# A change to a kernel

A Trainium2 kernel in raw Bass. Each change is traced through the code before it is run; then its result is given, and at the end why.

## The inputs

From the reference program:

~~~python
D_MODEL = 1024
BATCH = 1
SEQ = 512
DEPTH = 2
GRID_W = 64
CTX_LEN = 256
HEAD_DIM = 64
N_Q_HEADS = 8
N_KV_HEADS = 2
GQA_GROUP = N_Q_HEADS // N_KV_HEADS
ATTN_WIDTH = N_Q_HEADS * HEAD_DIM
KV_WIDTH = N_KV_HEADS * HEAD_DIM
CONV_GROUPS = 4
CONV_WIDTH = CONV_GROUPS * 64
CONV_K = 3
FOURIER_GROUPS = 4
FOURIER_GROUP_DIM = 64
FOURIER_WIDTH = FOURIER_GROUPS * FOURIER_GROUP_DIM
N_BRANCHES = 3
D_FF = 4 * D_MODEL
Q_BLOCK = 128
ROPE_THETA = 10000.0
ROPE_HALF = HEAD_DIM // 2
EPS = 1e-6
N_MOD = 6
OFF_B = 0
OFF_C = OFF_B + CONV_WIDTH
OFF_X = OFF_C + CONV_WIDTH
OFF_F = OFF_X + CONV_WIDTH
OFF_Q = OFF_F + FOURIER_WIDTH
OFF_K = OFF_Q + ATTN_WIDTH
OFF_V = OFF_K + KV_WIDTH
OFF_G = OFF_V + KV_WIDTH
IN_WIDTH = OFF_G + N_BRANCHES * D_MODEL
N_EVEN = (DEPTH + 1) // 2
N_ODD = DEPTH // 2
CONF_WIDTH = D_MODEL // 2
CONF_KERNEL = 31
LRU_WIDTH = D_MODEL // 2
LRU_HEADS = 8
LRU_HEAD_DIM = LRU_WIDTH // LRU_HEADS
LRU_CONV = 4
LRU_C = 8.0
AB_OUT = CONF_WIDTH + LRU_WIDTH
def setup_inputs(seed=0):
    out = dict(first_inputs(seed))
    for name, value in second_inputs(seed + 1).items():
        if name != "x":
            out[name + "_2"] = value
    return out
def setup_inputs(seed=0):
    import zlib
    import numpy as np
    out = dict(_drawn_inputs(seed))
    spreads = {}
    factors = {'ctx': 2.874,
     'g_q': 8.0,
     'g_k': 8.0,
     'conf_ln_b_2': 3.896,
     'lru_b_a_2': 22.341,
     'lru_b_x_2': 8.0}
    for name, (base, spread) in spreads.items():
        noise = np.random.default_rng([zlib.crc32(name.encode()), seed]).standard_normal(out[name].shape)
        drawn = base * np.exp(spread * noise) if base else spread * noise
        out[name] = __import__('jax').numpy.asarray(drawn.astype(out[name].dtype))
    for name, factor in factors.items():
        out[name] = (out[name] * factor).astype(out[name].dtype)
    return out
~~~

## The kernel

This version passes the check below. Parts that the changes do not touch are left out, as marked.

~~~python
from contextlib import ExitStack
import numpy as np
import concourse.bass as bass
from concourse import mybir
F32 = mybir.dt.float32
F32R = mybir.dt.float32r
ALU = mybir.AluOpType
ACT = mybir.ActivationFunctionType
AX_X = mybir.AxisListType.X
P = 128
D = 1024
KB = D // P
SEQ = 512
CTX = 256
DEPTH = 2
HEAD = 64
N_HEADS = 8
N_MOD = 6
# ... lines 19 to 27 left out
Z_B, Z_C, Z_X, Z_F, Z_Q, Z_K = 0, 2, 4, 6, 8, 12
# ... lines 29 to 31 left out
MOD_STEPS = tuple((i, k, s) for i in range(N_MOD) for k in range(KB) for s in range(2 if i < 2 else 1))
MOD_AT = tuple(u for u in range(60) for _ in range(2 if u % 16 == 4 else 1))
MOD_BUFFERS = 3
assert len(MOD_STEPS) == len(MOD_AT)
def mod_last(i, k):
    return max(n for n, (a, b, _) in enumerate(MOD_STEPS) if (a, b) == (i, k))
SHIFT = 96
FRONT = (Z_F, Z_F + 1, Z_K, Z_Q, "dft", Z_Q + 1, "mix", Z_Q + 2, Z_Q + 3,
         Z_C, Z_X, Z_B, Z_C + 1, Z_X + 1, Z_B + 1, Z_K + 1)
HEAD_BLOCKS = (Z_K, Z_Q, Z_Q + 1, Z_Q + 2, Z_Q + 3)
M_ORDER = (6, 7, 0, 1, 2, 3, 4, 5)
CONF_WIDTH = 31
QK_ORDER = (0, 4, 1, 5, 2, 6, 3, 7)
WARM, WARM_MIXED, WARM_POST = (4, 2, 8), (0, 2, 11), (2, 2, 11)
PE_TAPS = tuple(range(1, 17))
DVE_TAPS = (0,) + tuple(range(17, CONF_WIDTH))
# ... lines 48 to 53 stand in the diff
def mix_tiles(stream):
    return 2 if stream == "main" else 1
def fill_tiles(layer, stream):
    of, g0, n = HALF_GROUPS[layer, stream]
    out = []
    for i in range(16):
        out.append(("gate", i))
        for g in range(g0 + n * i // 16, g0 + n * (i + 1) // 16):
            out += [("mod", 2 * g), ("mod", 2 * g + 1)]
        if i % 4 == 3:
            out.append(("branch", i // 4))
    return out
def vector_columns():
    cols, at = {}, 0
    for name, n in (
        ("c", 8), ("c_ctx", 8), ("b_mod0", 48), ("b_mod1", 48),
# ... lines 70 to 80 left out
VCOL, N_VCOL = vector_columns()
def plan():
    steps, at = [], 0
    def add(kind, n, layer=0, stream="main"):
# ... lines 85 to 99 left out
    add("mod", FIRST)
# ... lines 101 to 120 left out
def stream_tiles(w):
# ... lines 122 to 146 left out
    def fill(layer, stream):
        w_in, of = w["w_in"][layer], HALF_GROUPS[layer, stream][0]
        for kind, i in fill_tiles(layer, stream):
            if kind == "gate":
                cols(w_in, 14 * P + i % 2 * D + M_ORDER[i // 2] * P, 1)
            elif kind == "mod":
# ... lines 153 to 175 left out
    for kind, layer, stream, at in plan()[0]:
        assert at == len(out), (kind, at, len(out))
        if kind == "mod":
# ... lines 179 to 237 left out
    for i in range(N_MOD):
# ... lines 239 to 241 left out
def vector_table(w):
    t = np.zeros((P, N_VCOL), np.float32)
    def put(name, v):
        at, n = VCOL[name]
# ... lines 246 to 289 left out
class Counts:
    def __init__(self):
        self.n, self.i, self.per, self.at = {}, None, {}, {}
    def now(self, sem, more=0):
        n = self.n.get(id(sem), 0) + more
        if self.i is not None and id(sem) in self.per:
            return self.i * self.per[id(sem)] + n
        assert self.i is None or n - more == self.at.get(id(sem), 0), "a count that changes in a loop"
        return n
    def next(self, sem, n=1):
        self.n[id(sem)] = self.n.get(id(sem), 0) + n
        return self.now(sem)
# ... lines 302 to 310 left out
def build(nc, ws, vecs, mats, ropes, x_in, ctx_in, bv_in, out, upto=None):
# ... lines 312 to 315 left out
    with ExitStack() as stack:
# ... lines 317 to 332 left out
        vec = sb("vec", [P, N_VCOL])
        mat = sb("mat", [P, 4 * P])
        mod = sb("mod", [P, DEPTH, N_MOD * KB, 2])
# ... lines 336 to 355 left out
        banks = stack.enter_context(nc.psum_tensor("bank4", [P, 4, SEQ], F32))
        bank = [banks[:, i, :] for i in range(4)]
# ... lines 358 to 378 left out
        def v(name, i=0):
            return vec[:, VCOL[name][0] + i:VCOL[name][0] + i + 1]
# ... lines 381 to 392 left out
        ss_ready = sem("ss_ready")
        root_ready = sem("root_ready")
# ... lines 395 to 494 left out
        s_mod_read = sem("mod_weights_used")
        s_chunk_sum = sem("mod_products_summed")
# ... lines 497 to 536 left out
        def ctx_shift(k):
            return mod[:, 1, k:k + 1, 1:2].rearrange("p a b -> p (a b)")
# ... lines 539 to 546 left out
        def gate_out(i):
            m, branch = M_ORDER[i // 2], i % 2
            return scr[:, m % 2, :] if branch else z[:, m, :]
        def attn_gate(m):
            return z[:, 12 + m if m < 4 else 4 + m, :]
        class Fill:
            def __init__(self, layer, stream, first, shares):
# ... lines 554 to 561 left out
                for t, (kind, i) in enumerate(self.tiles):
                    if kind != "mod" or i % 2 == 0:
                        self.job.append(len(self.reader))
                        for _ in range(4 if kind == "branch" else 1):
                            job("dve" if kind == "branch" else "act")
# ... lines 567 to 572 left out
                    if kind == "mod" and i % 2:
# ... lines 574 to 576 left out
                cost = {"gate": 8 * 3 * self.T, "branch": 8 * 3 * self.T, "mod": 8 * 256}
# ... lines 578 to 597 left out
        def branch_read(fl, pair_):
            t = fl.tiles.index(("branch", pair_))
            return fl.reader[fl.job[t] + 3][1]
        def rows_read(fl, half):
            t = fl.tiles.index(("mod", 2 * half))
# ... lines 603 to 615 left out
        h_rstd = z[:, 10, :]
        def deferred(kind, layer):
            return 1 if kind == "ml_in" else 2 * layer
        scaled_before = (0, 2, 6)
        def projected(u):
            return scr[:, 0, :] if u == 0 else z[:, QK_ORDER[u - 1], :] if u < 9 else z[:, 15, :]
        def renormed(k):
            return z[:, (8, 9, 11)[k % 3], :]
        def first_raw(u):
            return z[:, 12 + u, :]
        def square_at(k, first, last=None):
            return scr[:, 2 if k == first else 3 if k == last else k % 2, :]
        def mod_weights(tile):
            b = 10 + 2 * (tile % MOD_BUFFERS)
            return z[:, b:b + 2, :].rearrange("p a b -> p (a b)")
# ... lines 631 to 638 stand in the diff
        turn = [None]
        def grouped(eng, n, first, body, C, per=None, size=R):
            turns = n // size
            turn[0] = None
            if first + turns * size + LEAD > n_tiles:
                turns -= 1
            if turns > 1:
                with eng.Fori(0, turns, 1) as i:
                    C.enter(i, per or {})
                    turn[0] = i
                    for u in range(size):
                        body(first + u, u, i * size)
                    C.leave(turns)
                turn[0] = None
            else:
# ... lines 654 to 661 left out
        def _(sp):
            sp.dma_start(vec[:, :], vecs).then_inc(s_vec, 16)
# ... lines 664 to 692 left out
            for t in range(mid, end):
                load(t, ws[t], t - R + 1)
                for tile in range(N_MOD * KB):
# ... lines 696 to 716 left out
        def _(act):
# ... lines 718 to 737 left out
            def root(ps, T, count):
                nc.scalar.activation(scr[:, 2, :T], ps[:, :T], ACT.Sqrt, bias=eps[:, 0:1], scale=1.0 / count)\
                    .then_inc(root_ready, 1)
# ... lines 741 to 749 left out
            def column_roots(T, cols=root_cols):
                n = T // P
                nc.scalar.activation(cols[:, 0:n].rearrange("p (a b) -> p a b", b=1), banks[:, 0:n, 0:1], ACT.Sqrt,
                                     bias=eps[:, 0:1], scale=1.0 / D).then_inc(root_ready, 1)
# ... lines 754 to 772 left out
            def col(name, i, off):
                at0 = VCOL[name][0] + i
                return vec[:, at0:at0 + 1] if isinstance(off, int) else vec[:, bass.ds(off + at0, 1)]
# ... lines 776 to 942 left out
            def row_sent(h):
                if h == 7:
                    act.wait_ge(s_gated, 1)
                act.dma_start(row_of(h), row[0][h:h + 1, :].unsqueeze(1).to_broadcast([1, P, SEQ])).then_inc(s_row_at[h % 2], 16)
# ... lines 947 to 950 left out
            def ml_in(first):
# ... lines 952 to 973 left out
                act.wait_ge(act_own, C.now(act_own) - 1)
# ... lines 975 to 978 left out
                act.wait_ge(act_own, C.now(act_own))
# ... lines 980 to 1005 left out
                act.wait_ge(act_own, C.now(act_own))
            def step(ins):
                ins.then_inc(act_own, 1)
                act.wait_ge(act_own, C.next(act_own))
            def mlstm(first):
                prod0 = C.now(s_prod)
                def upper_part(n):
                    act.wait_ge(s_prod, C.next(s_prod))
                    k = C.now(s_prod) - prod0 - 1
                    if k >= 2:
                        act.wait_ge(s_pv, C.now(s_pv) + k - 1)
                    j = slice(n * P, SEQ)
                    nc.scalar.activation(kv[:, 8 + 2 * (k % 2), j], scr[:, 2 + k % 2, j], ACT.Copy).then_inc(s_prod_hi, 1)
                def numerator_square(h):
                    act.wait_ge(s_pv, C.now(s_pv) + 4 * (h + 1))
# ... lines 1021 to 1023 left out
                def roots(a, b):
                    act.wait_ge(s_total, b)
                    nc.scalar.activation(small[:, 32 + 4 * a:32 + 4 * b], bank[1][:, 4 * a:4 * b], ACT.Sqrt, scale=4.0 / P)\
                        .then_inc(root_ready, 1)
# ... lines 1028 to 1092 left out
            def norm(layer, stream, first, part):
# ... lines 1094 to 1104 left out
                upper(KB, lambda k: scr[:, k % 4, :T], lambda k: h_hi[:, k, :T],
                      lambda k: mod[:, layer, part * KB + k, s:s + 1],
# ... lines 1107 to 1145 left out
            def head_roots(n, T, ss0, rot0=None):
                act.wait_ge(ss_ready, ss0 + n + 1)
                w = 2 * (T // P)
                nc.scalar.activation(head_root(n, w), bank[0][:, 8 * n:8 * n + w], ACT.Sqrt, bias=eps[:, 0:1],
                                     scale=1.0 / HEAD).then_inc(root_ready, 1)
                act.wait_ge(s_head_rstd, C.next(s_head_rstd))
                nc.scalar.activation(scr[:, 0, :w * HEAD].rearrange("p (g d) -> p g d", d=HEAD),
                                     head_rstd(n, w).rearrange("p (g o) -> p g o", o=1).to_broadcast([P, w, HEAD]),
# ... lines 1154 to 1162 left out
            def front(layer, stream, first):
# ... lines 1164 to 1172 left out
                ss0 = C.now(ss_ready)
                rot0 = C.now(s_rot_read) if stream == "main" else None
# ... lines 1175 to 1205 left out
            def attention(layer, stream, first):
# ... lines 1207 to 1209 left out
                pv0, read0 = C.now(s_st), C.now(s_fill_read)
                def fill(i):
                    for t, k in fl.share(i):
# ... lines 1213 to 1226 left out
                        elif kind == "mod" and n % 2:
# ... lines 1228 to 1242 left out
                def exp_kept():
                    act.wait_ge(s_st, C.next(s_st))
                    k = C.now(s_st) - 1
# ... lines 1246 to 1249 left out
                def exp_upper():
                    k = C.now(s_st) - 1
# ... lines 1252 to 1355 left out
            def kv_tail():
                head_roots(0, CTX, C.now(ss_ready))
# ... lines 1358 to 1362 left out
            nc.scalar.activation(c_wide[:, :, 0:2], vec[:, 0:16].rearrange("p (s k) -> p k s", s=2), ACT.Silu)\
                .then_inc(s_silu, 1)
            nc.scalar.activation(c_act[:, :], vec[:, 0:16], ACT.Silu).then_inc(s_silu, 1)
            lam = vec[:, VCOL["lru_lam"][0]:VCOL["lru_lam"][0] + 4]
            step(nc.scalar.activation(small[:, 0:4], lam, ACT.Abs))
            nc.scalar.activation(small[:, 4:8], small[:, 0:4], ACT.Exp, scale=-1.0).then_inc(s_lam, 1)
            for n, (kind, layer, stream, first) in enumerate(steps):
                if kind == "mod":
# ... lines 1371 to 1408 left out
        def _(pe):
# ... lines 1410 to 1446 left out
            def column_norm(first, T, squares_before, spread, with_x):
# ... lines 1448 to 1451 left out
                C.next(root_ready)
# ... lines 1453 to 1456 left out
            def x_spread():
                pe.wait_ge(s_x_rstd, 1)
                for tt in range(SEQ // P):
                    m = nc.tensor.matmul(bank[3][:, tt * P:(tt + 1) * P], first_main[:, tt:tt + 1].to_broadcast([P, P]),
# ... lines 1461 to 1468 left out
            def spread_rstd(T, spread):
                pe.wait_ge(s_rstd, C.next(s_rstd))
                for tt in range(T // P):
                    m = nc.tensor.matmul(spread[:, tt * P:(tt + 1) * P], rstd_cols[:, tt:tt + 1].to_broadcast([P, P]),
# ... lines 1473 to 1476 left out
            def first_mod():
# ... lines 1478 to 1490 left out
                for t in range(FIRST):
# ... lines 1492 to 1501 left out
                    if t == KB + 4:
                        pe.wait_ge(s_bv, 16)
                        part_sums(CTX, 0, 1, True, True).then_inc(ss_ready, 1)
                        C.next(root_ready)
# ... lines 1506 to 1526 left out
            def head_sums(n, T):
# ... lines 1528 to 1533 left out
                C.next(root_ready)
            def head_spread(n, T, qn0):
                pe.wait_ge(s_head_rows, C.next(s_head_rows))
                if n >= 2:
                    pe.wait_ge(s_qn, qn0 + n - 1)
                for tt in range(T // P):
                    t = slice(tt * P, (tt + 1) * P)
                    m = nc.tensor.matmul(bank[1 + n % 2][:, t], scr[:, 0, t], ident, start=True, stop=True)
                m.then_inc(s_rspread, 1)
            def kv_norm1(first):
                k0 = C.now(lo_ready)
                C.next(lo_ready, KB)
                ready(first)
                product(first, CTX, h_hi, h_lo, before=blocks_ready(k0))
                part_sums(SEQ, 2, FF_SQUARES, True, False)
                part_sums(SEQ, 3, 1, False, True).then_inc(ss_ready, 1)
# ... lines 1550 to 1556 stand in the diff
                    m = nc.tensor.matmul(bank[0][:, 2 * tt:2 * tt + 2], ctx_k_square[:, tt * P:(tt + 1) * P],
                                         head_ones[:, 0:P:HEAD], start=True, stop=True)
                m.then_inc(ss_ready, 1)
                C.next(root_ready)
                v_turned("ctx", first + R)
                C.next(lo_ready)
            def front(layer, stream, first):
                T, nf = length(stream), mix_tiles(stream)
                k0, qn0 = C.now(lo_ready), C.now(s_qn) + (1 if layer else 0)
                C.next(lo_ready, KB)
                def z_tile(c, before=None):
                    ready(c)
                    product(c, T, h_hi, h_lo, before=before)
                abreast(first, 2, T, k0)
                if layer:
# ... lines 1572 to 1590 left out
                for parity in range(2):
                    at0 = parity * 2 * nkt
                    c = first + 6 + at0 // per
                    if at0 % per == 0:
                        ready(c)
                    for fb in range(2):
                        for idx in range(2 * nkt):
# ... lines 1598 to 1600 left out
                            m = three(bank[fb][:, parity * half:(parity + 1) * half], y_hi[:, b, a], y_lo[:, b, a],
                                      *w(c, at0 % per + idx, half), idx == 0, idx == 2 * nkt - 1)
# ... lines 1603 to 1625 left out
                pe.wait_ge(s_qn, C.now(s_qn))
                ready(c + 8)
                product(c + 8, T, h_hi, h_lo, o=bank[2][:, :T])
            def attention(layer, stream, first):
# ... lines 1630 to 1636 left out
                e0, e1 = C.now(s_exp), C.now(s_st)
                act0, dve0, score0, max0 = C.now(s_gate_read), C.now(s_fill_read), C.now(s_score), C.now(s_max)
                y_four = C.now(lo_ready)
# ... lines 1640 to 1646 left out
                def fill(i):
                    for t, k in fl.share(i):
# ... lines 1649 to 1655 left out
                        elif kind == "branch":
# ... lines 1657 to 1796 left out
            def w_o(T, first):
                k0 = C.now(lo_ready)
# ... lines 1799 to 1803 left out
            def ff(layer, stream, first):
                T = length(stream)
                k0 = C.now(lo_ready)
                C.next(lo_ready, KB)
                wide = 3 if (layer, stream) == (0, "main") else 2
                def body(c, u, off):
                    if u % 16 == 0:
                        abreast(c, wide, T, k0, off)
                    if u % 16 < wide:
                        return
                    ready(c, off)
                    if u % 16 < KB:
                        product(c, T, h_hi, h_lo)
                    else:
                        def hidden(k):
                            if u % 16 == KB and k > KB - R:
                                pe.wait_ge(post, off + (c - KB + k + 1 + R))
                        product(c, T, y_hi, y_lo, before=hidden)
                if (layer, stream) == (0, "main"):
# ... lines 1823 to 1838 stand in the diff
                k0 = C.now(lo_ready)
                C.next(lo_ready, split_first)
                def body(c, u, off):
                    ready(c, off)
                    product(c, SEQ, a_hi, a_lo, before=blocks_ready(k0) if u == 0 and split_first else None)
                grouped(pe, n, first, body, C)
            def ab(first):
                k0 = C.now(lo_ready)
                C.next(lo_ready, KB)
                def tile(n):
                    ready(first + n)
                    product(first + n, SEQ, h_hi, h_lo)
                abreast(first, 3, SEQ, k0)
                for n in range(3, AB_LRU):
                    tile(n)
# ... lines 1854 to 1907 left out
                for tt in range(4):
                    m = nc.tensor.matmul(bank[2][:, tt * P:(tt + 1) * P], rstd_cols[:, tt:tt + 1].to_broadcast([P, P]),
# ... lines 1910 to 1918 left out
            def last_norm(first, spread):
# ... lines 1920 to 1924 left out
                C.next(root_ready)
# ... lines 1926 to 1928 left out
            def mixed_norm(layer, first):
# ... lines 1930 to 1939 left out
                C.next(root_ready)
                spread_rstd(SEQ, bank[0])
                keep_warm(first, WARM_MIXED[2])
            def four_abreast(first):
                k0 = C.now(lo_ready)
# ... lines 1945 to 1960 left out
            def deferred_spread():
                pe.wait_ge(s_rstd, C.next(s_rstd))
                for tt in range(4):
                    m = nc.tensor.matmul(bank[0][:, tt * P:(tt + 1) * P], rstd_cols[:, tt:tt + 1].to_broadcast([P, P]),
                                         ident, start=True, stop=True)
                m.then_inc(s_h_spread, 1)
            def ml_in(first):
                four_abreast(first)
                part_sums(SEQ, 2, 1, True, True).then_inc(ss_ready, 1)
                C.next(root_ready)
# ... lines 1971 to 1981 left out
            def ffn(layer, first):
                four_abreast(first)
                for u in range(4, FFN_TILES):
# ... lines 1985 to 1987 left out
                    if pos < 2 * n:
                        product(c, SEQ, h_hi, h_lo)
                        if u == 4:
                            part_sums(SEQ, 2, 1, True, True).then_inc(ss_ready, 1)
                            C.next(root_ready)
# ... lines 1993 to 1999 left out
            def mlstm(first):
                pe.wait_ge(post, first - 2 + R)
                gate0, fill0, y0 = C.now(s_gate_read), C.now(s_fill_read), C.now(lo_ready)
# ... lines 2003 to 2062 left out
                def rstd_spread(h):
                    for tt in range(4):
                        m = nc.tensor.matmul(bank[2 * (h % 2)][:, tt * P:(tt + 1) * P],
                                             small[:, 4 * h + tt:4 * h + tt + 1].to_broadcast([P, P]), ident,
                                             start=True, stop=True)
                    m.then_inc(s_rspread, 1)
                st0, p0 = C.now(s_st), C.now(s_p)
# ... lines 2070 to 2108 left out
                C.next(root_ready, 2)
                C.next(s_gate_read, 15)
                C.next(s_fill_read, 8)
                l0, c = C.now(lo_ready), first + 15
# ... lines 2113 to 2130 left out
            for kind, layer, stream, first in steps:
                if kind == "mod":
# ... lines 2133 to 2135 left out
                elif kind == "roots":
                    pe.wait_ge(root_ready, C.now(root_ready))
                    part_sums(length(stream), 2, FF_SQUARES, True, False)
                    part_sums(length(stream), 3, 1, False, True).then_inc(s_ctx_sum, 1)
                    C.next(root_ready)
# ... lines 2141 to 2171 left out
        def _(dve):
            C = Counts()
            def step(ins, sem=dve_own):
                ins.then_inc(sem, 1)
                dve.wait_ge(sem, C.next(sem))
# ... lines 2177 to 2186 left out
            def lower_w(c, off=0):
                t = c + LEAD
                if isinstance(off, int) and t >= n_tiles:
                    return
                u = t % R
                dve.wait_ge(w_hi_ready, off + (t + 1))
                nc.vector.tensor_tensor(w_lo[:, u, :], raw[:, u, :], f(w_hi[:, u, :]), ALU.subtract).then_inc(w_ready, 1)
# ... lines 2194 to 2205 left out
            def norm(layer, stream, part):
                T, src, s = length(stream), x_of(stream), int(stream == "ctx")
                normed_parts(T, src, lambda k: gain[:, layer, part // 3, s, k:k + 1],
                             lambda k: mod[:, layer, part * KB + k, s:s + 1], None if part else first_main if (layer, stream) == (0, "main") else first_roots(stream),
                             None if part or (layer, stream) != (0, "ctx") else first_shift)
            def column_rstd(T, kept=None, between=None):
                if kept is None:
                    dve.wait_ge(root_ready, C.next(root_ready))
# ... lines 2214 to 2216 left out
                else:
                    dve.wait_ge(root_ready, C.now(root_ready))
# ... lines 2219 to 2224 left out
            def first_shift(k):
                if k == 2:
                    first_added(0)
                    dve.sem_inc(s_first_shift, 1)
                    lower_w(FIRST - LEAD)
                if k == 4:
                    lower_w(FIRST - LEAD + 1)
                if k == 7:
                    lower_w(FIRST - LEAD + 2)
            def normed_parts(T, src, gain_of, shift_of=None, kept=None, shift_made=None):
                column_rstd(T, kept)
                rstd = bank[3 if kept is first_main else 0]
                l0 = C.now(lo_ready)
# ... lines 2238 to 2274 left out
            def first_added(i):
                dve.wait_ge(s_first_cols, 2 - i)
                bias = vec[:, VCOL["b_mod0"][0] + i * KB:VCOL["b_mod0"][0] + (i + 1) * KB]
                for c in range(2):
                    step(nc.vector.tensor_tensor(mod[:, 0, i * KB + c:(i + 1) * KB:2, :],
                                                 first_columns(i)[:, c * KB:(c + 1) * KB].rearrange("p (q s) -> p q s", s=2),
                                                 bias[:, c:KB:2].rearrange("p (j o) -> p j o", o=1).to_broadcast([P, 4, 2]),
# ... lines 2282 to 2292 left out
            def gains(layer, half, conditions=2):
                sc, g = (3 * half + 1) * KB, VCOL[f"g{half + 1}_{layer}"][0]
                for s in range(conditions):
                    step(nc.vector.scalar_tensor_tensor(gain[:, layer, half, s, :], mod[:, layer, sc:sc + KB, s],
                                                        1.0, vec[:, g:g + KB], ALU.add, ALU.mult))
            def z_tile(c):
                lower_w(c)
# ... lines 2300 to 2309 left out
            def head_rstds(n, T):
                w = 2 * (T // P)
                dve.wait_ge(root_ready, C.next(root_ready))
# ... lines 2313 to 2319 left out
                    step(nc.vector.tensor_tensor(b, b, z[:, 13, :T], ALU.add), s_rot_read)
                dve.wait_ge(s_rspread, C.next(s_rspread))
                step(nc.vector.tensor_tensor(b, b, bank[1 + n % 2][:, :T], ALU.mult), s_qn)
            def key_parts(stream, block=Z_K):
                T = length(stream)
                c0 = 0 if stream == "main" else SEQ
                cols = slice(c0, c0 + T)
                step(nc.vector.tensor_copy(y_hi[:, 0, :T], z[:, block, :T]))
                step(nc.vector.tensor_tensor(y_lo[:, 0, :T], z[:, block, :T], f(y_hi[:, 0, :T]), ALU.subtract))
                for g in range(2):
                    s = slice(g * HEAD, (g + 1) * HEAD)
                    issue(nc.vector.tensor_copy(k_pair[0:HEAD, g, cols], f(y_hi[s, 0, :T])))
                    issue(nc.vector.tensor_copy(k_one[0:HEAD, g, cols], f(y_hi[s, 0, :T])))
                    step(nc.vector.tensor_copy(k_pair[HEAD:P, g, cols], f(y_lo[s, 0, :T])))
            def kv_norm1(first):
# ... lines 2335 to 2340 stand in the diff
                head_rstds(0, CTX)
                v_lower("ctx")
                head_normed(0, CTX, False, CTX_K)
                key_parts("ctx", CTX_K)
            def front(layer, stream, first):
                T, nf, main = length(stream), mix_tiles(stream), stream == "main"
                for fb in range(2):
                    z_tile(first + fb)
                    early, late = z[:, Z_F + fb, 0:T // 2], z[:, Z_F + fb, T // 2:T]
                    issue(nc.vector.tensor_tensor(z[:, Z_C + fb, 0:T // 2], early, late, ALU.add))
                    step(nc.vector.tensor_tensor(z[:, Z_C + fb, T // 2:T], early, late, ALU.subtract))
                    both(z[:, Z_C + fb, :T], y_hi[:, 2 + fb, :T], y_lo[:, 2 + fb, :T])
                if layer:
                    kv_tail()
                z_tile(first + 2)
                z_tile(first + 3)
                lower_w(first + 4)
# ... lines 2358 to 2363 left out
                for c in range(first + 6, first + 6 + nf):
                    lower_w(c)
# ... lines 2366 to 2377 left out
                head_rstds(1, T)
                head_normed(0, T, main)
                key_parts(stream)
                z_tile(c + 2)
                head_rstds(2, T)
                head_normed(1, T, main)
                z_tile(c + 3)
                head_rstds(3, T)
                head_normed(2, T, main)
                z_tile(c + 4)
                head_rstds(4, T)
                head_normed(3, T, main)
                conv(layer, T, 0)
                z_tile(c + 5)
                head_normed(4, T, main)
# ... lines 2393 to 2400 stand in the diff
                z_tile(c + 8)
            def conv(layer, T, b):
                o, u, wv = z[:, Z_X + b, :T], z[:, Z_C + b, :T], lambda j: v(f"w_conv{layer}", 2 * j + b)
                step(nc.vector.tensor_tensor(u, u, o, ALU.mult))
                step(nc.vector.tensor_scalar(o, u, wv(1), None, ALU.mult))
                step(nc.vector.scalar_tensor_tensor(o[:, 1:T], u[:, 0:T - 1], wv(0), o[:, 1:T], ALU.mult, ALU.add))
                step(nc.vector.scalar_tensor_tensor(o[:, 0:T - 1], u[:, 1:T], wv(2), o[:, 0:T - 1], ALU.mult, ALU.add))
                step(nc.vector.tensor_tensor(o, o, z[:, Z_B + b, :T], ALU.mult))
                both(o, y_hi[:, b, :T], y_lo[:, b, :T])
            q_own = [0]
            def queries(h, T):
                b, s = h // 2, slice(h % 2 * HEAD, (h % 2 + 1) * HEAD)
                nc.vector.tensor_copy(y_hi[s, 6 + h % 2, :T], z[s, Z_Q + b, :T]).then_inc(dve_own, 1)
                q_own[0] = C.next(dve_own)
            def query_parts(h, T):
                b, s = h // 2, slice(h % 2 * HEAD, (h % 2 + 1) * HEAD)
                other, slot = slice(HEAD - h % 2 * HEAD, P - h % 2 * HEAD), 6 + h % 2
                dve.wait_ge(dve_own, q_own[0])
                nc.vector.tensor_copy(y_hi[other, slot, :T], f(y_hi[s, slot, :T])).then_inc(s_q, 1)
                nc.vector.tensor_tensor(y_lo[0:HEAD, slot, :T], z[s, Z_Q + b, :T], f(y_hi[s, slot, :T]),
                                        ALU.subtract).then_inc(s_q, 1)
                C.next(s_q, 2)
            def attention(layer, stream, first):
                T, main = length(stream), stream == "main"
                fl, (pro, per) = fill_of(layer, stream, first), shares(stream)
                step_banks, slots = (2, 1) if main else (1, 2)
                n_kt = KT_ALL if main else CTX // P
                nq = T // P
                gate0, score0 = C.now(s_gate_read), C.now(s_score)
# ... lines 2430 to 2436 stand in the diff
                            if k < 7:
                                dve.wait_ge(s_part, C.next(s_part))
                            else:
                                done(c)
                            dve.wait_ge(s_gate_read, gate0 + gate_read(fl, 4 * n + k // 2))
                            o, ps = gate_out(4 * n + k // 2)[:, :T], fl.bank(job + k // 2)
                            step(nc.vector.scalar_tensor_tensor(o, o, 1.0, ps, ALU.add, ALU.mult),
# ... lines 2444 to 2449 stand in the diff
                    dve.wait_ge(s_mod_cols, C.next(s_mod_cols))
                    b0 = VCOL[f"b_mod{fl.of}"][0] + 2 * half
                    step(nc.vector.tensor_tensor(mod[:, fl.of, 2 * half:2 * half + 2, :],
                                                 fl.bank(job)[:, 0:4].rearrange("p (j s) -> p j s", s=2),
                                                 vec[:, b0:b0 + 2].rearrange("p (j o) -> p j o", o=1)
                                                 .to_broadcast([P, 2, 2]), ALU.add), s_fill_read)
                    if half in (7, 19):
                        gains(fl.of, half // 12)
                def maxima(h, qt):
                    n = C.next(s_score)
                    dve.wait_ge(s_score, n)
                    slot = (n - score0 - 1) % slots
                    view = ring[:, step_banks * slot:step_banks * (slot + 1), :].rearrange("p a b -> p (a b)")
                    nc.vector.reduce_max(mx[:, h % 2, qt:qt + 1], view[:, 0:n_kt * P], AX_X).then_inc(s_max, 1)
                    C.next(s_max)
                def parts():
                    dve.wait_ge(s_exp, C.next(s_exp, 2))
                    k = C.next(s_p)
                    if k > 2:
                        dve.wait_ge(s_pv, k - 2)
                    src, b = z[:, 13 + (k - 1) % 2, :T], 4 + (k - 1) % 2
                    nc.vector.tensor_tensor(y_lo[:, b, :T], src, f(y_hi[:, b, :T]), ALU.subtract).then_inc(s_p, 1)
                def reciprocals(half, parts=(0, 1)):
                    for i in parts:
                        if i == 0:
                            dve.wait_ge(s_on, C.next(s_on, 8))
                        o = scr[:, 2 + half, i * T // 2:(i + 1) * T // 2]
                        step(nc.vector.reciprocal(o, o), s_recip)
                for qt in range(nq):
                    maxima(0, qt)
                    fill(qt)
# ... lines 2481 to 2488 stand in the diff
                    if not main:
                        if h:
                            x_add(h - 1)
                        if more:
                            maxima(h + 1, 0)
                        parts()
                        fill(i)
                        if more:
                            maxima(h + 1, 1)
                        if h + 2 < N_HEADS:
                            queries(h + 2, T)
                            query_parts(h + 2, T)
                        fill(i + 1)
                        fill(i + 2)
                        if h == 5:
# ... lines 2504 to 2517 left out
                    if h + 2 < N_HEADS:
                        queries(h + 2, T)
                        query_parts(h + 2, T)
# ... lines 2521 to 2533 left out
            def merge(stream, first):
# ... lines 2535 to 2544 left out
                    g, ps = attn_gate(m)[:, :T], bank[m // 2] if m % 2 else ring[:, at_tile % R, :]
                    step(nc.vector.scalar_tensor_tensor(g, g, 1.0, ps[:, :T], ALU.add, ALU.mult))
                    issue(nc.vector.tensor_tensor(z[:, m, :T], z[:, m, :T], g, ALU.add), t_ready)
                def low(m):
                    dve.wait_ge(hi_ready, C.next(hi_ready))
                    issue(nc.vector.scalar_tensor_tensor(h_lo[:, m, :T], z[:, m, :T], 0.5, f(h_hi[:, m, :T]), ALU.mult,
                                                         ALU.subtract), lo_ready)
                z_tile(first)
                z_tile(first + 1)
                lower(4, lambda k: z[:, Z_Q + k, :T], lambda k: y_lo[:, 4 + k, :T], lambda k: y_hi[:, 4 + k, :T],
                      before=normed)
                dve.sem_inc(s_free, 1)
                for m in range(2, KB):
                    z_tile(first + m)
# ... lines 2559 to 2571 stand in the diff
                g = part * KB + m
                g = mod[:, layer, g, s:s + 1] if isinstance(m_off, int) else \
                    mod[:, layer, bass.ds(m_off + g, 1), s:s + 1].rearrange("p o n -> p (o n)")
                o = at(xs[:, :, :T], m, m_off)
                step(nc.vector.scalar_tensor_tensor(o, ring[:, c % R, :T], g, o, ALU.mult, ALU.add), post)
                return o
            def w_o(layer, stream, first):
                T = length(stream)
                for u in range(KB):
                    lower_w(first + u)
                    if u < KB - 1:
                        add_squares(residual(first + u, u, 0, 0, layer, stream, 2), T, start=u == 0)
# ... lines 2584 to 2589 stand in the diff
                    for n in range(len(MOD_STEPS)):
                        if MOD_AT[n] == u:
                            i, k, s = MOD_STEPS[n]
                            tile = i * KB + k
                            if s == 0:
                                dve.wait_ge(s_mod_in[tile % MOD_BUFFERS], 16 * (tile // MOD_BUFFERS + 1))
                            o, c_col = mod_products(i, s), c_act[:, s * KB + k:s * KB + k + 1]
                            if k == 0:
                                ins = nc.vector.tensor_scalar(o, mod_weights(tile), c_col, None, ALU.mult)
                            else:
                                dve.wait_ge(s_mod_read, n - 1 if i < 2 else n)
# ... lines 2601 to 2607 stand in the diff
                        nc.vector.reciprocal(rstd_cols[:, :CTX // P], first_roots("ctx")[:, :CTX // P]).then_inc(s_rstd, 1)
                        C.next(s_rstd)
                    if u == 56:
                        dve.wait_ge(s_rspread, C.next(s_rspread))
                    blocks, lows = CTX_BLOCKS.get(u, ()), CTX_LOWS.get(u, ())
                    for n in range(2):
                        for k in blocks[n:n + 1]:
                            ctx_block(k)
                        for k in lows[n:n + 1]:
                            ctx_low(k)
                def ctx_block(k):
                    if k >= 4:
                        dve.wait_ge(lo_ready, C.now(lo_ready))
                    issue(nc.vector.scalar_tensor_tensor(ctx_normed(k), xc[:, k, :], gain[:, 1, 0, 1, k:k + 1],
                                                         bank[0][:, :CTX], ALU.mult, ALU.mult), t_ready)
                def ctx_low(k):
# ... lines 2624 to 2637 stand in the diff
                    if between:
                        between()
                    if m < KB:
                        dve.wait_ge(evac, C.next(evac))
                        step(nc.vector.tensor_tensor(z[:, m % 2, :T], scr[:, m % 2, :T], scr[:, m % 2, :T], ALU.mult))
                        step(nc.vector.tensor_copy(y_hi[:, m, :T], z[:, m % 2, :T]))
                        step(nc.vector.tensor_tensor(y_lo[:, m, :T], z[:, m % 2, :T], f(y_hi[:, m, :T]),
                                                ALU.subtract), post)
                    else:
                        if m == 2 * KB - 1:
                            squares_done()
                        o = residual(c, m - KB, off, 0, layer, stream, 5)
                        if m == 2 * KB - 1:
                            last_squares(o, T)
                        else:
# ... lines 2653 to 2658 left out
            def post_norm(gain_of):
# ... lines 2660 to 2667 left out
                dve.wait_ge(s_x, C.now(s_x))
            def mix_out(layer, first):
                for u in range(KB):
                    if layer or u:
                        lower_w(first + u)
# ... lines 2673 to 2679 left out
            def passed(n, first):
                def body(c, u, off):
                    lower_w(c, off)
# ... lines 2683 to 2685 left out
            def ab(first):
                def lower_tile(n):
                    lower_w(first + n)
# ... lines 2689 to 2848 left out
            def residual_parts(i, first, mixed, gain):
                column_rstd(SEQ, between=lambda: lower_w(first))
                for k in range(KB + 2):
# ... lines 2852 to 2868 left out
                    if k == KB:
                        lower_w(first + 1)
                dve.wait_ge(s_h_sum, 7 * (i + 1))
                squares_done()
            def ffn(layer, first):
                i = deferred("ffn", layer)
                residual_parts(i, first, f"post_mix{layer}", f"pre_ffn{layer}")
                for u in range(2, 5):
                    lower_w(first + u)
                dve.wait_ge(root_ready, C.next(root_ready))
                nc.vector.reciprocal(rstd_cols[:, :], root_cols[:, :]).then_inc(s_rstd, 1)
                C.next(s_rstd)
                lower_w(first + 5)
                lower_w(first + 6)
# ... lines 2883 to 2896 left out
                for u in range(4, FFN_TILES):
                    c = first + u
                    pos, n = (u % 24, 8) if u < 48 else (u - 48, 6)
                    if u > 6:
                        lower_w(c)
# ... lines 2902 to 2934 left out
            def ml_in(first):
                i = deferred("ml_in", 1)
                residual_parts(i, first, "post_ffn0", "pre_mix1")
                for u in range(2, 5):
                    lower_w(first + u)
                dve.wait_ge(root_ready, C.next(root_ready))
# ... lines 2941 to 2947 left out
                l0 = C.now(lo_ready)
# ... lines 2949 to 2963 left out
                lower_w(first + 5)
# ... lines 2965 to 2971 left out
                lower_w(first + 6)
# ... lines 2973 to 2977 left out
                lower_w(first + 7)
# ... lines 2979 to 2991 left out
                lower_w(first + 8)
# ... lines 2993 to 3004 left out
            def mlstm(first):
                prod0 = C.now(s_prod)
# ... lines 3007 to 3038 left out
                def fill(h, n):
                    if h == 7 and n > 1:
                        return
                    if n % 2 == 0:
                        lower_w(first + 2 * h + n // 2)
                    if n == 3:
                        v_lower(h + 1)
                def rstds(a, b):
                    dve.wait_ge(root_ready, C.next(root_ready))
# ... lines 3048 to 3055 left out
                p0, gate0 = C.now(s_p), C.now(s_gate_read)
                weights(0, 0)
                lower_w(first - 1)
# ... lines 3059 to 3107 left out
            lam = vec[:, VCOL["lru_lam"][0]:VCOL["lru_lam"][0] + 4]
# ... lines 3109 to 3121 left out
            step(nc.vector.tensor_scalar(o_bias[:, :], vec[:, VCOL["ml_b"][0] + 8:VCOL["ml_b"][0] + 16], 0.5, None, ALU.mult))
            for o, name, n in ((half_b, "ab_b", 8), (half_ba, "lru_ba", 4), (half_bx, "lru_bx", 4)):
                step(nc.vector.tensor_scalar(o[:, :], vec[:, VCOL[name][0]:VCOL[name][0] + n], 0.5, None, ALU.mult))
# ... lines 3125 to 3129 left out
            for g in range(2):
                step(nc.vector.tensor_tensor(head_pick[:, g * HEAD:(g + 1) * HEAD],
                                             ident[:, 32 * g:32 * g + 1].to_broadcast([P, HEAD]),
                                             ident[:, HEAD + 32 * g:HEAD + 32 * g + 1].to_broadcast([P, HEAD]), ALU.add))
            for kind, layer, stream, first in steps:
                if kind == "mod":
                    xc_square_sum()
                    first_added(1)
                    gains(0, 0)
                elif kind == "norm1" and (layer, stream) == (0, "ctx"):
                    dve.wait_ge(root_ready, C.next(root_ready))
                    norm(0, "ctx", 0)
                    step(nc.vector.tensor_copy(v_bias[:, :], bias_columns))
                elif kind == "roots":
                    C.next(root_ready)
# ... lines 3145 to 3195 left out
~~~

## The check

Each version is built for the chip and then run in the instruction-level simulator with its race detector on. The run must end, and the outputs must be finite and agree with the reference within bounds. A version can fail by a data race, a semaphore race, a deadlock, NaN or inf, wrong values, a read of memory that it has not written, or a refusal by the build. The simulator fills memory that was never written with NaN and refuses most reads of bytes that still belong to an earlier tile.

## Change 1, to the kernel above

~~~diff
--- before.py
+++ after.py
@@ -48,6 +48,7 @@
 PAD = 16
 POOL_ADDS = 5
 FF_SQUARES = 7
+LATE_SUMS = 4
 FIRST_WARM = (1, 1, 1, 2, 6)
 AB_GATE_TILE = (5, 7, 10, 12)
 AB_LRU, AB_GELU, AB_TAPS, AB_TILES = 8, 13, 17, 25
@@ -631,8 +632,9 @@
         def mod_products(i, s):
             b = 2 + 2 * (2 * (i % 2) + s)
             return z[:, b:b + 2, :].rearrange("p a b -> p (a b)")
-        def mod_sums(i):
-            return bank[2 + i % 2][:, 0:2 * KB].rearrange("p (j s) -> p j s", s=2)
+        def mod_sums(i, late=0):
+            at0 = 16 * late
+            return bank[2 + i % 2][:, at0:at0 + 2 * KB].rearrange("p (j s) -> p j s", s=2)
         def summed_after(u):
             return [i for i in range(N_MOD) if u == MOD_AT[mod_last(i, KB - 1)] + 2]
         ff_main = next(at0 for kind, layer, stream, at0 in steps if (kind, layer, stream) == ("ff", 0, "main"))
@@ -1550,7 +1552,9 @@
                 C.next(root_ready)
                 ready(first + 1)
                 product(first + 1, CTX, h_hi, h_lo)
+                mod_sum(LATE_SUMS, 1)
                 spread_rstd(SEQ, bank[0])
+                mod_sum(LATE_SUMS + 1, 1)
             def kv_tail(first):
                 pe.wait_ge(sq_ready, C.next(sq_ready))
                 for tt in range(CTX // P):
@@ -1823,16 +1827,17 @@
                     for u in range(64):
                         body(first + u, u, 0)
                         for i in summed_after(u):
-                            mod_sum(i)
+                            if i < LATE_SUMS:
+                                mod_sum(i)
                         if u == 52:
                             spread_rstd(CTX, bank[0])
                 else:
                     grouped(pe, 64, first, body, C, size=16)
-            def mod_sum(i):
+            def mod_sum(i, late=0):
                 pe.wait_ge(s_mod_read, mod_last(i, KB - 1) + 1)
                 for j in range(KB):
                     for s in range(2 if i < 2 else 1):
-                        m = nc.tensor.matmul(mod_sums(i)[:, j, s:s + 1], mod_products(i, s)[:, j * P:(j + 1) * P],
+                        m = nc.tensor.matmul(mod_sums(i, late)[:, j, s:s + 1], mod_products(i, s)[:, j * P:(j + 1) * P],
                                              ones[:, 0:1], start=True, stop=True)
                 m.then_inc(s_chunk_sum, 1)
             def plain(n, first, a_hi, a_lo, split_first=KB):
@@ -2335,6 +2340,8 @@
                 lower_w(first)
                 normed_parts(SEQ, x, lambda k: gain[:, 1, 0, 0, k:k + 1], lambda k: mod[:, 1, k:k + 1, 0:1].rearrange("p a b -> p (a b)"))
                 dve.wait_ge(evac, C.next(evac))
+                for i in range(LATE_SUMS, N_MOD):
+                    mod_added(i, 1)
                 posted()
                 z_tile(first + 1)
             def kv_tail():
@@ -2393,8 +2400,9 @@
                 z_tile(c + 6)
                 step(nc.vector.memset(scr[:, 2:4, :], 1.0))
                 step(nc.vector.memset(f(y_lo[HEAD:SHIFT, 6:8, :T]), 0.0))
-                queries(0, T)
-                query_parts(0, T)
+                for h in range(2):
+                    queries(h, T)
+                    query_parts(h, T)
                 z_tile(c + 7)
                 conv(layer, T, 1)
                 dve.sem_inc(s_free, 1)
@@ -2430,7 +2438,7 @@
                 def fill(i):
                     for t, k in fl.share(i):
                         (kind, n), c, job = fl.tiles[t], first + t, fl.job[t]
-                        if k == 0:
+                        if k == 0 and kind != "branch":
                             lower_w(c)
                         if kind == "branch" and k % 2:
                             m, branch = M_ORDER[2 * n + k // 4], k // 2 % 2
@@ -2444,6 +2452,8 @@
                                  dve_own if branch else s_fill_read)
                             if branch:
                                 step(nc.vector.tensor_tensor(z[:, m, :T], z[:, m, :T], o, ALU.add), s_fill_read)
+                            if k == 7:
+                                lower_w(c)
                         if k == 7 and t in fl.columns:
                             columns(*fl.columns[t])
                 def columns(half, job):
@@ -2481,8 +2491,6 @@
                     if qt == 0:
                         v_lower(stream)
                 fill(nq)
-                queries(1, T)
-                query_parts(1, T)
                 parts()
                 for h in range(N_HEADS):
                     more, i = h + 1 < N_HEADS, pro + per * h
@@ -2559,13 +2567,13 @@
                 for m in range(KB + 1):
                     if m < KB:
                         c = first + KB + m // 2
-                        if m % 2 == 0:
-                            lower_w(c)
                         sum_of(m, c)
                         if m % 2:
                             posted()
                     if m:
                         low(m - 1)
+                    if m < KB and m % 2:
+                        lower_w(c)
             def residual(c, m, off, m_off, layer, stream, part):
                 T, xs, s = length(stream), x_of(stream), int(stream == "ctx")
                 done(c, off)
@@ -2584,6 +2592,14 @@
                     else:
                         squares_done()
                         last_squares(residual(first + u, u, 0, 0, layer, stream, 2), T)
+            def mod_added(i, late=0):
+                dve.wait_ge(s_chunk_sum, i + 1)
+                b0, n = VCOL["b_mod1"][0] + i * KB, 2 if i < 2 else 1
+                step(nc.vector.tensor_tensor(mod[:, 1, i * KB:(i + 1) * KB, 0:n], mod_sums(i, late)[:, :, 0:n],
+                                             vec[:, b0:b0 + KB].rearrange("p (j o) -> p j o", o=1)
+                                             .to_broadcast([P, KB, n]), ALU.add))
+                if i in (1, 4):
+                    gains(1, i // 3, n)
             def ff(layer, stream, first):
                 T = length(stream)
                 def mod_step(u):
@@ -2601,7 +2617,7 @@
                                 ins = nc.vector.scalar_tensor_tensor(o, mod_weights(tile), c_col, o, ALU.mult, ALU.add)
                             ins.then_inc(s_mod_read, 1)
                     for i in range(N_MOD):
-                        if u - 1 in [a for a in range(64) if i in summed_after(a)]:
+                        if i < LATE_SUMS and u - 1 in [a for a in range(64) if i in summed_after(a)]:
                             mod_added(i)
                     if u == 50:
                         dve.wait_ge(root_ready, C.now(root_ready))
@@ -2624,14 +2640,6 @@
                     dve.wait_ge(hi_ready, C.next(hi_ready))
                     issue(nc.vector.scalar_tensor_tensor(h_lo[:, k, :CTX], ctx_normed(k), ctx_shift(k), f(h_hi[:, k, :CTX]),
                                                          ALU.add, ALU.subtract), lo_ready)
-                def mod_added(i):
-                    dve.wait_ge(s_chunk_sum, i + 1)
-                    b0, n = VCOL["b_mod1"][0] + i * KB, 2 if i < 2 else 1
-                    step(nc.vector.tensor_tensor(mod[:, 1, i * KB:(i + 1) * KB, 0:n], mod_sums(i)[:, :, 0:n],
-                                                 vec[:, b0:b0 + KB].rearrange("p (j o) -> p j o", o=1)
-                                                 .to_broadcast([P, KB, n]), ALU.add))
-                    if i in (1, 4):
-                        gains(1, i // 3, n)
                 def body(c, u, off, between=None):
                     m = u % 16
                     lower_w(c, off)
~~~

### Trace

1. Hunks in order.
 - `LATE_SUMS = 4` is added.
 - `mod_sums(i, late)` moves to columns 16:32 of `bank[2 + i % 2]` when late.
 - PE `kv_norm1` gains `mod_sum(4, 1)` before `spread_rstd(SEQ, bank[0])` and `mod_sum(5, 1)` after it.
 - PE `ff` skips sums 4 and 5, and `mod_sum` takes `late`.
 - DVE `kv_norm1` gains `mod_added(4, 1)` and `mod_added(5, 1)`.
 - DVE `front` prepares queries 0 and 1, and `attention` loses `queries(1)`/`query_parts(1)`.
 - DVE `fill` moves `lower_w(c)` of a branch tile from k = 0 to k = 7.
 - `merge` moves `lower_w(c)` behind `low(m - 1)`.
 - `mod_added` leaves `ff` for the engine's scope, and `ff` calls it only for i < 4.

2. Names. PE `kv_norm1` calls `mod_sum`, defined later in the same engine body, and DVE `kv_norm1` likewise calls `mod_added`. Both are looked up when called, after all the defs. `late=0` leaves sums 0..3 on columns 0:16 as before. Late columns 16:32 are inside a 512-column bank, and each matmul writes one fp32 column with `ones[:, 0:1]` moving, as before.

3. Counts. `MOD_STEPS` has 2·8·2 + 4·8 = 64 entries. The waits are `mod_last(4, 7) + 1` = 56 and `mod_last(5, 7) + 1` = 64. DVE raises `s_mod_read` once per entry during `ff`, so both values arrive before `kv_norm1`. `s_chunk_sum` gets increments 1..4 in `ff`, then 5 and 6, always from PE in order. `mod_added(4)` waits for 5 and `mod_added(5)` for 6, which matches.

4. Could the two engines block each other in `kv_norm1`? PE runs the product, sum 4, the wait on `s_rstd`, the spread, then sum 5. DVE runs `normed_parts`, which starts with `column_rstd` and so provides `s_rstd`; then it waits on `evac`, and only after that for 5 and 6. Nothing PE needs for sum 5 sits behind `mod_added`. No cycle appears.

5. Do the product tiles live long enough? `mod_products(4, 0)` is z[2:4] and `mod_products(5, 0)` is z[6:8]. The printed part of the `ff` tail writes z[0] and z[1] (`z[:, m % 2, :T]`), and the weight ring is z[10:16]. The places of `ctx_normed`, of `CTX_K` and of the ACT evacuation in `kv_norm1` are left out, so they are not guessed at. The later `front` refills z[6] and z[7] by evacuating products that PE issues after both late sums; the Trainium skill's TensorE page says matmuls complete in program order, so an evacuation that waits for such a product is behind the sums' reads.

6. Bank 2 during sum 4. `column_roots` on ACT reads `banks[:, 0:n, 0:1]`, with n = 4 for SEQ, so it touches column 0 of banks 0..3. The `part_sums` before `ss_ready` feed it. Does `mod_sum(4, 1)` wait for that read? Between the `ss_ready` increment and the late sum, the printed PE lines are `C.next(root_ready)`, `ready(first + 1)` and `product(first + 1, ...)`; the first only counts. `ready` is left out. So no printed line orders ACT's read of bank 2 column 0 before the write to bank 2 columns 16:32.

7. What follows from step 6? The bytes differ: column 0 against 16..31. The finished column sums keep their data, because, as the Trainium skill's PSUM page states, a first matmul clears bits over the bank, not data, and nothing accumulates on column 0 afterwards. Values are therefore safe. The same page warns that two engines in one bank and quadrant at one moment collide even at disjoint columns. Here a whole product lies between `ss_ready` and the late sum, so an actual overlap needs ACT to be late; but that is timing, not an order. This remains a possible B if the check counts unordered use of a bank rather than of bytes.

8. Sum 5 is cleaner. It follows `spread_rstd`, whose `pe.wait_ge(s_rstd, ...)` is met only after DVE's wait on `root_ready`, hence after ACT's read. `mod_added(4)` may read bank 2 while sum 5 writes bank 3, which are different banks. The spread writes bank 0, and `normed_parts` reads bank 0.

9. Consumers of the late modulation. Part 4 is a scale and feeds `gains(1, 1, 1)`, that is `gain[:, 1, 1, 0, :]`; part 5 is a gate. Both belong to the second half of layer 1. `kv_norm1` itself uses `gain[:, 1, 0, 0]` and `mod[:, 1, 0:8]`, which come from i = 1 and i = 0, still added in `ff`. With n = 1 the add covers condition 0 only, as before.

10. Queries. For h = 1: b = 0, s = 64:128, slot 7. It reads z[Z_Q], already scaled (and in the main stream rotated) by `head_normed(1)` earlier in `front`. It writes `y_hi` slot 7 and `y_lo[0:64]` slot 7. The memset immediately above writes only `y_lo[64:96, 6:8]`, disjoint from that. `conv(layer, T, 1)` writes slot 1. `s_q` reaches 2 and then 4, from DVE in order; head 1's pair keeps its place, and `queries(2)` still comes in the head loop. Each `query_parts` waits on `q_own[0]`, renewed per head, so the copy has landed. Removing the old pair takes away no wait that `parts()` relied on: that has its own `s_exp` wait.

11. Branch tiles. A call `lower_w(c)` lowers tile c + LEAD; the calls `FIRST - LEAD`, +1 and +2 fit LEAD = 3. Let branch c be 4: tile 7 is lowered at k = 7 instead of k = 0. PE needs tiles 4, 5 and 6 meanwhile, lowered by calls 1, 2 and 3, so branch 4 can finish. The next tile's call is still after it, so the `w_ready` count keeps its order. If a share splits the branch, score and exp work between uses no tile beyond c. For the last tiles the same argument holds.

12. Merge. m = 0: sum 0. m = 1: sum 1, `posted`, `low(0)`, `lower_w(first + 8)`. m = 3: `lower_w(first + 9)`. m = 7: `lower_w(first + 11)`, and m = 8 only `low(7)`. Four calls remain, in order. `low(m - 1)` waits on `hi_ready`, which ACT produces from sums already issued; tile `first + 8` was lowered three calls earlier. ACT's interleaving here is left out, but no printed wait asks for the delayed tile.

13. Weighing. Counts, consumers, query slots and reordered lowering close on printed lines. The riskiest new access is the write of bank 2 columns 16:32 beside ACT's read of column 0; `at0 = 16 * late` keeps the bytes apart, though no printed wait keeps the bank apart. A bank conflict is possible rather than certain, with a full product in between. The forecast leans to a pass, with B as the main alternative.

Verdict before the run: it passes the check (chance of passing: 60 in 100).

### Result

The version failed with a data race.

~~~text
PsumBankConflict: PSUM bank conflict (core 0): PE WRITE(bank4) and the earlier Activation READ(bank4) both use PSUM bank 2, partitions 0-31, and nothing orders them: the earlier instruction is Activation instruction #768 and engine PE is only synchronized with Activation instructions through #765.
Prior Instruction I-2191 : ACT Activation wait:S[ss_ready]>=14 out=[dt.float32@small_set+48:[[64, 128], [1, 4]]] in=[dt.float32@bank4_set:[[2048, 128], [512, 4]], dt.float32@eps_set:[[1, 128], [1, 1]], 0.0009765625, 0] func=ActivationFunctionType.Sqrt  update:S[root_ready]++1
Current Instruction I-10963 :  PE Matmult wait:S[mod_weights_used]>=56 out=[dt.float32@bank4_set+1040:[[2048, 128], [1, 1]]] in=[dt.float32@mat_set:[[512, 128], [1, 1]], dt.float32@z_set+1024:[[8192, 128], [1, 128]]] start_tensor_calc=True stop_tensor_calc=True tile_size=(128, 128) tile_position=(0, 0) 
~~~

## Trying a fix

Step 6 found this: Activation #768 (I-2191, `ss_ready` at 14) reads bank 2, and PE's I-10963 from `mod_sum(LATE_SUMS, 1)` knows Activation only through #765. PE must wait for that instruction's `root_ready` increment, already counted by `C.next(root_ready)`; waiting here keeps the sum's place.

~~~diff
--- before.py
+++ after.py
@@ -1553,4 +1553,5 @@
                 ready(first + 1)
                 product(first + 1, CTX, h_hi, h_lo)
+                pe.wait_ge(root_ready, C.now(root_ready))
                 mod_sum(LATE_SUMS, 1)
                 spread_rstd(SEQ, bank[0])
~~~

The wait puts the root's read of banks 0 to 3 before the late sum. The root needs only `ss_ready`, raised earlier by PE, and the spread already depends on it through DVE, so no new cycle appears. The next root increment follows a later PE sum, so the count is safe. The remaining risk is a hidden race on z[2:4] or z[6:8], whose users in left-out lines may reuse them before the late sums read. Chance of passing: 72 in 100.

The patched version passed the check.

The run confirms that the added wait orders the late write after ACT's read; the patched version was not run on a chip. The patch cures the fault and keeps both late sums in place. It gives up the overlap of sum 4 with the root. Moving `mod_sum(LATE_SUMS, 1)` behind `spread_rstd` would also order it, through `s_rstd`. No z race showed, the risk that the forecast placed in left-out lines.

## Why change 1 failed

The deciding rule comes from the message and the PSUM page: two engines in one bank and quadrant need an order, even at different columns. Before the change, PE's next printed write to `banks` came after `spread_rstd`'s wait on `s_rstd`, which DVE raises after its own `root_ready` wait. By the page an overlap on a chip raises `PSUM_COLLISION` and can corrupt the read; whether one occurs depends on timing.

The trace in hindsight. Steps 6 and 7 found the exact pair, and step 13 then discounted it. Step 7 said of the product in between "that is timing, not an order", yet step 13 leaned on that product and called the conflict "possible rather than certain". The missing order is in the program, and the checker reports it whatever the timing.

Step 7 left open whether the check counts use "of a bank rather than of bytes"; the message answers that it counts the bank. The bodies of `ready` and `product` are left out, and the message shows that they supply no such order. Step 7's "Values are therefore safe" is false for an overlap, since the PSUM page says colliding readers mostly get wrong data.

Step 8 was right: sum 5 comes after the wait in `spread_rstd`. The patched run does not test that order by itself, because the added wait on `root_ready` also stands before sum 5.

To carry over. When a matmul is moved ahead of a wait in its own queue, list every other engine that may still read or write any column of its PSUM bank in the quadrants that the matmul writes, strided accesses across banks included, and find the wait that orders each one. A `C.next` without a `wait_ge`, or a long matmul in between, is no order.
